# A change to a kernel

A Trainium2 kernel in raw Bass. Each change is traced through the code before it is run; then its result is given, and at the end why.

## The inputs

From the reference program:

~~~python
D_MODEL = 1024
BATCH = 1
SEQ = 512
DEPTH = 1
MOBA_HEADS = 8
MOBA_HEAD_DIM = 64
MOBA_BLOCK = 256
MOBA_TOPK = 3
MOBA_Q_CHUNK = 32
GLA_HEADS = 4
GLA_DK = D_MODEL // 2 // GLA_HEADS
GLA_DV = D_MODEL // GLA_HEADS
GLA_GATE_RANK = 16
GLA_GATE_TAU = 16.0
GLA_CHUNK = 64
T5_BUCKETS = 32
T5_MAX_DIST = 128
D_FF = 4 * D_MODEL
EPS = 1e-6
MOBA_WIDTH = MOBA_HEADS * MOBA_HEAD_DIM
GLA_K_WIDTH = GLA_HEADS * GLA_DK
GLA_V_WIDTH = GLA_HEADS * GLA_DV
IN_SPLIT_SIZES = (MOBA_WIDTH, MOBA_WIDTH, MOBA_WIDTH,
                  GLA_K_WIDTH, GLA_K_WIDTH, GLA_V_WIDTH, GLA_GATE_RANK, GLA_V_WIDTH,
                  D_MODEL, D_MODEL)
IN_SPLIT_POINTS = tuple(sum(IN_SPLIT_SIZES[:i + 1]) for i in range(len(IN_SPLIT_SIZES) - 1))
D_IN = sum(IN_SPLIT_SIZES)
DEPTH_2 = 2
FOX_HEADS = 8
FOX_HEAD_DIM = 64
FOX_WIDTH = FOX_HEADS * FOX_HEAD_DIM
RET_HEADS = 4
RET_HEAD_DIM = 128
RET_WIDTH = RET_HEADS * RET_HEAD_DIM
MIX_WIDTH = FOX_WIDTH + RET_WIDTH
D_FF_2 = 4 * D_MODEL
def setup_inputs(seed=0):
    out = dict(first_inputs(seed))
    for name, value in second_inputs(seed + 1).items():
        if name != "x":
            out[name + "_2"] = value
    return out
def setup_inputs(seed=0):
    import zlib
    import numpy as np
    out = dict(_drawn_inputs(seed))
    spreads = {}
    factors = {'moba_q_norm_g': 8.0,
     'moba_k_norm_g': 8.0,
     'gla_gate_bias': 3.581,
     'gla_out_norm_g': 3.25,
     'ret_gn_g_2': 8.0}
    for name, (base, spread) in spreads.items():
        noise = np.random.default_rng([zlib.crc32(name.encode()), seed]).standard_normal(out[name].shape)
        drawn = base * np.exp(spread * noise) if base else spread * noise
        out[name] = jnp.asarray(drawn.astype(out[name].dtype))
    for name, factor in factors.items():
        out[name] = (out[name] * factor).astype(out[name].dtype)
    return out
~~~

## The kernel

This version passes the check below. Parts that the changes do not touch are left out, as marked.

~~~python
from contextlib import ExitStack
import numpy as np
import concourse.bass as bass
from concourse import mybir
F32 = mybir.dt.float32
F32R = mybir.dt.float32r
U32 = mybir.dt.uint32
ALU = mybir.AluOpType
ACT = mybir.ActivationFunctionType
AX = mybir.AxisListType
KB = 1024
S = 512
# ... lines 13 to 17 left out
WHOLE = slice(0, S)
# ... lines 19 to 48 left out
        self.handle, self.n, self.at = handle, 0, {}
    def up(self, *key, by=1):
        self.n += by
        if Signal.counting:
            assert key not in self.at, key
            self.at[key] = self.n
        assert self.at[key] == self.n, key
        return self.handle, by
    def mark(self, key):
        if Signal.counting:
            self.at[key] = self.n
        assert self.at[key] == self.n, key
    def __getitem__(self, key):
        key = key if isinstance(key, tuple) else (key,)
        return self, (self.at.get(key, 0) if Signal.counting else self.at[key])
class Waits:
    def __init__(self, e):
        self.e, self.past = e, {}
    def wait_ge(self, *events):
        most = {}
        for signal, value in events:
            if value > max(self.past.get(signal, 0), most.get(signal, 0)):
                most[signal] = value
        for signal, value in most.items():
            self.past[signal] = value
            self.e.wait_ge(signal.handle, value)
class Counting:
    def same(self, *args, **kw):
        return self
    matmul = transpose = activation = tensor_tensor = scalar_tensor_tensor = tensor_scalar = same
    tensor_copy = memset = copy_predicated = tensor_tensor_scan = tensor_tensor_reduce = same
# ... lines 80 to 86 stand in the diff
        self.cols(w_in, 1536, 1792)
        self.pair(w_in, 2)
        self.cols(w_in, 1792, 2176)
        self.pair(w_in, 3)
        self.cols(w_in, 2176, 2560)
        self.values(w_in, 2560, 3584)
        self.cols(w_in, 3584, 3600)
        self.cols(w_in, 3600, 4624)
        self.cols(w_in, 4624, 5648)
        self.cols(w_in, 5648, 6672)
        for c in (0, 512):
            self.slab(w_bm, 0, 4, c, c + 512, "B")
        self.gates = len(self.slabs)
        self.cols(w_bg, 0, 1024)
        self.cols(w_out, 0, 1024)
# ... lines 102 to 108 stand in the diff
            self.pair(w_in2[L], 1 - L)
            self.cols(w_in2[L], 1536, 1544)
            self.values(w_in2[L], 1024, 1536)
            self.cols(w_in2[L], 1544, 1672)
            self.pair(w_in2[L], 2)
            self.cols(w_in2[L], 1672, 1928)
            self.pair(w_in2[L], 3)
            self.values(w_in2[L], 2568, 3080)
            self.cols(w_in2[L], 1928, 2568)
            self.cols(w_in2[L], 3080, 3592)
            self.cols(w_out2[L], 0, 1024)
# ... lines 120 to 125 stand in the diff
        nk, ncol = k1 - k0, c1 - c0
        cuts = {"T": [(0, nk, j, min(j + 128, ncol)) for j in range(0, ncol, 128)],
                "V": [(j, j + 2, 0, ncol) for j in range(0, nk, 2)],
                "B": [(0, nk, j, j + 256) for j in range(0, ncol, 256)]}[kind]
        self.pieces += [(len(self.slabs), 0, c) for c in cuts]
        self.slabs.append([(v, nk, ncol, 0)])
    def pair(self, src, j):
        v = src.rearrange("(k p) c -> p k c", p=128)
        self.pieces += [(len(self.slabs), part, (0, 8, 0, 128)) for part in range(2)]
        self.slabs.append([(v[:, :, c:c + 128], 8, 128, o) for o, c in ((0, 128 * j), (1024, 512 + 128 * j))])
    def cols(self, src, c0, c1, k0=0, k1=8):
        for c in range(c0, c1, 256):
            self.slab(src, k0, k1, c, min(c + 256, c1), "T")
    def values(self, src, c0, c1):
        for c in range(c0, c1, 512):
            for k in (0, 4):
                self.slab(src, k, k + 4, c, c + 512, "V")
    def fours(self, src, c0, c1):
        v = src.rearrange("(k p) c -> p k c", p=128)
        for c in range(c0, c1, 256):
            n = len(self.slabs)
            self.sums |= {len(self.pieces) + 1, len(self.pieces) + 2}
            self.pieces += [(n, 0, cut) for cut in ((0, 8, 0, 128), (0, 8, 0, 128), (0, 8, 0, 128), (4, 8, 128, 256))]
            self.slabs.append([(v[:, :, c:c + 256], 8, 256, 0)])
    def width(self, i):
        return self.pieces[i][2][3] - self.pieces[i][2][2]
    def tiles(self, i, stage, wh, wl, u):
        n, part, (k0, k1, c0, c1) = self.pieces[i]
        _, nk, ncol, o = self.slabs[n][part]
        src = stage[n % 2][:, o:o + nk * ncol].rearrange("p (k c) -> p k c", k=nk)[:, k0:k1, c0:c1]
        m, size = c1 - c0, (k1 - k0) * (c1 - c0)
# ... lines 157 to 161 left out
class Walk:
    def __init__(self, weights, own, high=nothing, low=nothing, sums=nothing):
        self.weights, self.own = weights, own
        self.high, self.low, self.sums = high, low, sums
        self.quads, self.rest = 0, []
        self.ring, self.slot, self.freed = [0, 1, 2, 3], {}, [None] * 7
# ... lines 168 to 176 left out
    def widen(self, *key):
        self.mark(*key)
        for u in (4, 5, 6):
            self.freed[u] = key
# ... lines 181 to 185 left out
    def release(self, i):
        self.freed[self.slot[i]] = i
# ... lines 188 to 190 left out
    def ready(self):
        return self.prepared < len(self.weights.pieces) and len(self.ring) > (self.prepared in self.weights.sums)
    def prepare(self, apart=False):
        if not self.ready():
            return None
        pieces = [self.prepared]
        if pieces[0] in self.weights.sums:
            pieces.append(pieces[0] + 1)
        slots = []
        for i in pieces:
            self.prepared += 1
            u = self.slot[i] = self.ring.pop(0)
            slots.append((i, u, self.freed[u]))
        if len(slots) == 2:
            self.sums(*slots)
# ... lines 206 to 213 left out
    def piece(self, ahead=None, more=0):
# ... lines 215 to 219 left out
        while self.prepared < min(i + (ahead or self.ahead) + more, len(self.weights.pieces), most) and self.ready():
# ... lines 221 to 238 left out
    def step(self):
# ... lines 240 to 245 left out
    def finish(self):
        while self.beside:
            self.step()
    def after(self, n, f):
        self.pending.append([n, f])
    def tick(self):
# ... lines 252 to 257 left out
        while self.credit >= 1.0:
            self.credit -= 1.0
            self.step()
    def gemm(self, x, nk, tile, evict, more=0):
        i = self.piece(more=more)
        for c in range(max(1, self.weights.width(i) // 128)):
# ... lines 264 to 335 left out
        for _ in range(n):
            yield
        f()
class Heads:
# ... lines 340 to 343 left out
    def room(self, walk, j):
        while j > 1 and not self.scored[j - 2]:
            walk.step()
# ... lines 347 to 397 left out
def build(nc, xT, w_in, gate_up, w_bm, w_bg, w_out, w_up, w_down, w_in2, w_out2, w_ff1, w_ff2,
          consts, params, out, vrev, cneg):
    ctx = ExitStack()
    with ctx:
        base = -(-nc.sbuf_base // 64) * 64
        def at(name, off_kb, shape, dt=F32):
            return nc.alloc_sbuf_tensor_at(name, shape, dt, offset=base + int(off_kb * KB))
        def signal(name):
            return Signal(ctx.enter_context(nc.semaphore(name)))
        gemm, pe_attn, pe_gla, pe_ret, pe_sum = PE = [
            signal(f"s_pe_{n}") for n in ("gemm", "attention", "gla", "retention", "sum")]
        w_low, vec_x, vec_attn, vec_gla, vec_ret, vec_norm = DVE = [
# ... lines 410 to 426 left out
        def over(*key, of=every):
            return [s[key] for s in of]
        def slot_over(freed):
            if freed is None:
                return []
            return over(*freed) if isinstance(freed, tuple) else [gemm["piece", freed]]
        weights = Weights(w_in, w_bm, w_bg, w_out, w_up, w_down, w_in2, w_out2, w_ff1, w_ff2)
        stage = [at(f"stage{i}", 8 * i, [128, 2048]) for i in range(2)]
# ... lines 435 to 439 left out
        ws = [at(f"ws{i}", 32 + 4 * i, [128, 2, 4, 128]) for i in range(4)]
        ws += [at(f"wxs{i}", 115 + off, [128, 2, 4, 128]) for i, off in enumerate((54, 62, 84))]
# ... lines 442 to 526 left out
        sums = at("x_sums", g0 + 96, [128, 4, 4])
        parking = bass.AP(tensor=vrev.tensor, offset=vrev.offset, ap=[[S, 128], [128 * S, 8], [1, S]])
# ... lines 529 to 536 left out
        def tensor(e):
            on = Waits(e)
            w = Walk(weights, PE)
            w.released = lambda i: gemm.mark(("piece", i))
            free = [[] for _ in range(8)]
            def tile(hi_x, lo_x, ready):
                def step(i, c, b, k, nk, kx=None, tok=WHOLE):
                    kx = k if kx is None else kx
                    _, hi, lo = weights.tiles(i, stage, wh, wl, w.slot[i])
                    cs_ = slice(128 * c, min(128 * c + 128, weights.width(i)))
# ... lines 547 to 553 left out
                    on.wait_ge(w_low[i])
# ... lines 555 to 557 left out
                return step
            def tile_thin(hi_x, lo_x, ready):
                def step(i, b, k):
                    _, hi, lo = weights.tiles(i, stage, wh, wl, w.slot[i])
                    m = weights.width(i)
                    both = wh[w.slot[i]][:, 0:8 * (32 + m)].rearrange("p (k c) -> p k c", k=8)
                    on.wait_ge(w_high[i], w_low[i], *ready(k), *(free[b] if k == 0 else ()))
# ... lines 565 to 568 left out
                return step
            def tile_tok(hi_x, lo_x, ready):
                def step(i, n, b, k, q):
                    _, hi, lo = weights.tiles(i, stage, wh, wl, w.slot[i])
# ... lines 573 to 576 left out
                    on.wait_ge(w_low[i])
# ... lines 578 to 580 left out
                return step
            def product(F, g, p):
                def step(i, name, piece, b, k0, k):
                    u = w.slot[i + piece]
                    _, hi, lo = weights.tiles(i + piece, stage, wh, wl, u)
# ... lines 586 to 600 left out
                    on.wait_ge(w_low[i + piece])
# ... lines 602 to 604 left out
                return step
# ... lines 606 to 656 left out
            def first_scale():
                rms_mean(("rms", 0), vec_norm["sum", 7])
# ... lines 659 to 914 left out
            for L in range(2):
# ... lines 916 to 942 left out
                def first_heads(L=L, a=a, fox=fox):
                    on.wait_ge(vec_attn["sums", L], *free[6])
                    for i in range(4):
                        t = e.transpose(banks[6][:, 8 * i:8 * i + 8], cs[:, 128 * i:128 * i + 128], ident[0:8, 0:8])
                    t.then_inc(*pe_attn.up("sums", L))
# ... lines 948 to 954 left out
                def ev_r(j, L=L, made=made):
                    def evict(i, c, b):
                        w.late[b] = True
                        def second():
# ... lines 959 to 961 left out
                        w.put_off(nothing, second)
# ... lines 963 to 1026 left out
                while not begun:
                    w.step()
                w.pace = 0.66
                for j in range(4):
                    w.gemm("P", 8, Px, frees((act_x, ("ev",))))
                w.finish()
                w.mark("retained", L)
                w.widen("wide", 1 + L)
                N = 2 * L
                Qo = tile(Qhi, Qlo, lambda k: [vec_x["Q", "out", N, k]])
                w.two("Q", Qo, [frees((vec_x, ("ev",)))] * 2)
                w.mark("norm", N)
                norm_tile(N, 0)
                norm_tile(N, 1)
                for j in range(2, 5):
                    w.gemm("Q", 8, Qo, frees((vec_x, ("ev",))), more=int(j == 4))
                    norm_tile(N, j)
                w.mark("hidden", F)
                Pn = last_three(N, F, [frees((act_x, ("up", F)))] * 4)
                for j in ff(F, ALPHA, 4, 5, Pn):
                    if j == 0:
                        w.mark("norm", N + 1)
                    norm_tile(N + 1, j)
            last_three(3, 2, None)
        def landed(i):
            n, part, _ = weights.pieces[i]
            return first_in[0, 1] if n == 0 and part else staged[n % 2][n, len(weights.slabs[n]) - 1 if n else 0]
        def turns_over(a):
            return [vec_attn["y", a, 7], vec_attn["max", a, 31], pe_attn["weighed", a, 7], pe_attn["turned", a, 31]]
        def vector(e):
            on = Waits(e)
            def low(i, u, freed):
# ... lines 1059 to 1064 stand in the diff
                if m > 16:
                    t.then_inc(*w_low.up(i))
                    return
                t.then_inc(*w_low.up("low", i))
# ... lines 1069 to 1086 stand in the diff
                on.wait_ge(high)
                if scale is None:
                    t = e.tensor_tensor(lo, src, hi.bitcast(F32), ALU.subtract)
                else:
                    t = e.scalar_tensor_tensor(out=lo, in0=src, scalar=scale, in1=hi.bitcast(F32),
                                               op0=ALU.mult, op1=ALU.subtract)
                t.then_inc(*vec_x.up(*key))
            class Attention:
                def __init__(self, a, vv_, pS_, PT_, bias_of, bias_in, began):
                    self.a, self.vv, self.pS, self.PT = a, vv_, pS_, PT_
                    self.bias_of, self.bias_in, self.began = bias_of, bias_in, began
                bias = normalise = exponential = weigh = nothing
                def scores(self, n):
                    a, c, width, b, p = self.a, n, 128 * (n % 4 + 1), 4 + n % 2, self.pS[n % 4]
                    on.wait_ge(pe_attn["scores", a, n], *self.bias_in(n),
                               *([pe_attn["turned", a, n - 4]] if n > 3 else self.began(n)))
                    t = e.tensor_tensor_reduce(p[:, 0:width], banks[b][:, 0:width], self.bias_of(n), -1.0, 3.0e38,
                                               ALU.add, ALU.min, nm[:, c:c + 1])
                    t.then_inc(*vec_attn.up("max", a, n))
                def reciprocal(self, n):
                    on.wait_ge(act_attn["exp", self.a, n])
                    e.reciprocal(ri[:, n:n + 1], sm[:, n:n + 1]).then_inc(*vec_attn.up("reciprocal", self.a, n))
                def turn(self, n):
                    a, i = self.a, n % 4
                    hi, lo = (turned(x, i) for x in self.PT)
                    src = banks[6][:, 0:128 * (i + 1)].rearrange("p (j q) -> p j q", j=i + 1)
                    on.wait_ge(act_attn["high", a, n])
                    e.tensor_tensor(lo, src, hi.bitcast(F32), ALU.subtract).then_inc(*vec_attn.up("low", a, n))
                def end(self, h):
                    a = self.a
                    dst = yf[hp(h), :] if a else ym[hp(h), h // 2, :]
                    on.wait_ge(act_attn["y", a, h])
                    e.tensor_tensor(dst, banks[7][0:64, :], dst, ALU.add).then_inc(*vec_attn.up("y", a, h))
# ... lines 1120 to 1122 left out
            def queries_low(a, heads, j, src, scale):
                heads.room(w, j)
                for h in (2 * j, 2 * j + 1):
                    qs, r, other = tiles_of(a, h)[0], hp(h), hp(h + 1)
                    on.wait_ge(act_x["q high", a, h])
                    t = e.scalar_tensor_tensor(out=qs[other, :], in0=src[r, :], scalar=scale, in1=qs[r, :].bitcast(F32),
# ... lines 1129 to 1156 left out
            t5 = bass.AP(tensor=prm[:, :].tensor, offset=V_T5, ap=[[V_END, 33], [1, 8], [0, 16]])
# ... lines 1158 to 1160 left out
            for k in range(11):
# ... lines 1162 to 1166 left out
                if k == 3:
                    on.wait_ge(act_norm["first", 0])
                    e.tensor_copy(accq[:, :], sq[0][:, :]).then_inc(*vec_norm.up("sum", 0))
                elif k > 3:
                    on.wait_ge(act_norm["first", k - 3], vec_norm["sum", k - 4])
                    t = e.tensor_tensor(accq[:, :], accq[:, :], sq[(k - 3) % 2][:, :], ALU.add)
                    t.then_inc(*vec_norm.up("sum", k - 3))
# ... lines 1174 to 1195 left out
            def ev_val(m):
                def evict(i, c, b):
                    on.wait_ge(gemm["tile", i, c], act_norm["rms", 0], act_norm["first", 7], vec_norm["sum", 7])
# ... lines 1199 to 1235 left out
            def ev_thin(dst, *events):
                def evict(i, b):
                    m = weights.width(i)
# ... lines 1239 to 1241 left out
                    e.tensor_tensor(dst, dst, banks[b][0:m, :], ALU.add).then_inc(*vec_x.up("ev", i, 0))
# ... lines 1243 to 1251 left out
            def gates(hd):
# ... lines 1253 to 1255 left out
                t = e.tensor_scalar(tm2[:, :], banks[4][:, :], prm[:, V_GB + hd:V_GB + hd + 1], 0.0, ALU.add, ALU.min)
# ... lines 1257 to 1261 left out
                t = e.tensor_tensor_scan(b16[:, :], rst[:, :], tm1[:, :], 0.0, ALU.mult, ALU.add)
                t.then_inc(*vec_gla.up("scan", hd))
                first, second = (bass.AP(tensor=b16[:, :].tensor, offset=o, ap=[[S, 128], [128, 3]]) for o in (128 + 63, 127))
                on.wait_ge(vec_gla["scan", hd], *([act_gla["e", hd - 1]] if hd else []))
                e.tensor_tensor(gd, first, second, ALU.add).then_inc(*vec_gla.up("g", hd))
                half = bass.AP(tensor=b16[:, :].tensor, offset=0, ap=[[S, 128], [128, 4], [1, 64]])
                end = bass.AP(tensor=b16[:, :].tensor, offset=63, ap=[[S, 128], [128, 4], [0, 64]])
# ... lines 1269 to 1279 left out
            def gla():
# ... lines 1281 to 1286 left out
                gmb = bass.AP(tensor=gmask[:, :].tensor, offset=0, ap=[[128, 128], [0, 4], [1, 128]])
                for hd in range(4):
# ... lines 1289 to 1295 left out
                    for n in range(3):
                        b = 5 - n % 2
                        if n:
                            on.wait_ge(pe_gla["state", hd, n], act_gla["state", hd, n - 1])
                            t = e.tensor_tensor(Sst[:, 4 + n, :], Sst[:, n, :], banks[b][:, 0:256], ALU.add)
# ... lines 1301 to 1314 left out
                    e.tensor_tensor(sq[0][:, :], sq[0][:, :], sq[1][:, :], ALU.add).then_inc(*vec_gla.up("squares", hd))
# ... lines 1316 to 1362 left out
            for j in range(8):
                def ev_bg(i, c, b, j=j):
# ... lines 1365 to 1368 left out
                    e.tensor_tensor(gh[:, j, :], gh[:, j, :], gm[:, j, :], ALU.add).then_inc(*vec_gla.up("mix", j))
                w.gemm("P", 8, nothing, ev_bg)
                split_low(Qhi[:, j, :], Qlo[:, j, :], gh[:, j, :], act_x["Q", "mixed", j], ("Q", "mixed", j))
            for j in range(8):
                def ev_out(i, c, b, j=j):
                    on.wait_ge(gemm["tile", i, c], xr_in["in"], vec_x["Q", "mixed", j])
                    e.tensor_tensor(H[:, j, :], banks[b][:, :], xr[:, j, :], ALU.add).then_inc(*vec_x.up("ev", i, c))
# ... lines 1376 to 1379 left out
                on.wait_ge(act_norm["second", j])
                if j == 0:
                    e.tensor_copy(accq[:, :], sq[0][:, :]).then_inc(*vec_norm.up("sum2", 0))
                else:
                    on.wait_ge(vec_norm["sum2", j - 1])
                    t = e.tensor_tensor(accq[:, :], accq[:, :], sq[j % 2][:, :], ALU.add)
# ... lines 1386 to 1397 left out
            def x_sum(N, m):
                quarter = [[H[:, k:k + 4, sl] for sl in HALVES] for k in (0, 4)]
                one, other, op = {1: (quarter[0][0], quarter[0][1], ALU.subtract),
                                  2: (quarter[1][1], x_sums[0][:, :, :], ALU.add),
# ... lines 1402 to 1404 left out
                on.wait_ge(act_norm["final", N, 7, 1], *({2: [vec_x["T sum", F, 1]], 4: [vec_x["T sum", F, 2]]}.get(m, [])))
                e.tensor_tensor(x_sums[m - 1][:, :, :], one, other, op).then_inc(*vec_x.up("T sum", F, m))
# ... lines 1407 to 1411 left out
            def combined(F, g, p):
                key = (F, g, p)
                def after(i, name, b):
                    o = banks[b][:, 0:256]
                    second = rl[1][:, 256:512]
# ... lines 1417 to 1419 left out
                    if name == "Q5":
                        before = (F, g, 2 * p - 1) if p else (F, g - 1, 7)
                        on.wait_ge(gemm["product", i, name], vec_x["U", F, g, p], act_x["square", *before])
                        e.tensor_tensor(second, o, uu, ALU.add).then_inc(*vec_x.up("V", *key))
                    if name == "Q7":
                        on.wait_ge(gemm["product", i, name], vec_x["V", F, g, p])
                        e.tensor_tensor(second, o, second, ALU.subtract).then_inc(*vec_x.up("c22", *key))
                    if name == "Q3":
                        before = (F, g, 2 * p - 2) if p else (F, g - 1, 6)
                        on.wait_ge(gemm["product", i, name], act_x["square", *before])
                        e.tensor_tensor(rl[0][:, 256:512], o, uu, ALU.add).then_inc(*vec_x.up("c12", *key))
# ... lines 1431 to 1457 left out
            def ev_down(j, scale=None, *events):
                def evict(i, c, b):
                    on.wait_ge(gemm["tile", i, c], *h_over[j])
                    if scale:
                        t = e.scalar_tensor_tensor(out=H[:, j, :], in0=H[:, j, :], scalar=scale, in1=banks[b][:, :],
                                                   op0=ALU.mult, op1=ALU.add)
                    else:
                        t = e.tensor_tensor(H[:, j, :], H[:, j, :], banks[b][:, :], ALU.add)
# ... lines 1466 to 1477 left out
            def norm_tile(N, j):
# ... lines 1479 to 1481 left out
                else:
                    on.wait_ge(*h_over[j], vec_norm["acc", N, j - 1], *([pe_sum["centre", N]] if j > 1 else []))
                    e.tensor_tensor(accq[:, :], accq[:, :], H[:, j, :], ALU.add).then_inc(*vec_norm.up("acc", N, j))
# ... lines 1485 to 1489 left out
            def deviate(N, k, hf, add=True):
# ... lines 1491 to 1494 left out
                if k:
                    squared.append((k, hf))
                    if add and len(squared) > 1:
                        add_squares(N)
            def add_squares(N):
                while squared:
# ... lines 1501 to 1503 left out
                    t = e.tensor_tensor(acc2[:, sl], acc2[:, sl], sq[k % 2][:, sl], ALU.add)
# ... lines 1505 to 1507 left out
            def late(N, j, hf, summed, add):
                sl = HALVES[hf]
                if summed:
                    before = (j - 1, hf) if j > 5 else (7, 0) if hf else (4,)
                    on.wait_ge(vec_x["late", N, j, hf], vec_norm["acc", N, *before])
                    t = e.tensor_tensor(accq[:, sl], accq[:, sl], H[:, j, sl], ALU.add)
                    t.then_inc(*vec_norm.up("acc", N, j, hf))
                deviate(N, j, hf, add)
            def last_three(N, F, scale, nxt, last_wide=False):
# ... lines 1517 to 1519 left out
                def part(p, hf, summed=True, add=True):
                    j, sl, b = 5 + p, HALVES[hf], (low_, high_)[hf][p]
                    on.wait_ge(gemm["half", tail[p], hf], *h_over[j])
                    if scale:
                        t = e.scalar_tensor_tensor(out=H[:, j, sl], in0=H[:, j, sl], scalar=scale, in1=banks[b][:, sl],
                                                   op0=ALU.mult, op1=ALU.add)
                    else:
                        t = e.tensor_tensor(H[:, j, sl], H[:, j, sl], banks[b][:, sl], ALU.add)
# ... lines 1528 to 1532 left out
                    late(N, j, hf, summed, add)
# ... lines 1534 to 1601 left out
                part(1, 1, add=False)
# ... lines 1603 to 1608 left out
                part(2, 1, add=False)
# ... lines 1610 to 1644 left out
            for L in range(2):
# ... lines 1646 to 1663 left out
                e.tensor_scalar(lsb, zf, prm[0:8, V_BF + L:V_BF + L + 1], 0.0, ALU.add, ALU.min).then_inc(
# ... lines 1665 to 1667 left out
                e.memset(one8, 1.0).then_inc(*vec_attn.up("one", L))
                on.wait_ge(vec_attn["one", L])
                t = e.tensor_tensor_scan(cs[:, :], one8, lsg, 0.0, ALU.mult, ALU.add)
                t.then_inc(*vec_attn.up("sums", L))
                on.wait_ge(vec_attn["sums", L])
                e.tensor_scalar(lsb, cs[:, :], -1.0, None, ALU.mult).then_inc(*vec_attn.up("cneg", L))
                def first_heads(L=L, a=a, fox=fox, ph=ph[0]):
                    on.wait_ge(pe_attn["sums", L])
# ... lines 1676 to 1684 left out
                def ev_r(j, L=L, made=made, rotated=rotated, ph=ph[0]):
                    sc = 1.0 if j < 4 else float(128 ** -0.5)
                    def evict(i, c, b):
# ... lines 1688 to 1698 left out
                        def second_half():
# ... lines 1700 to 1703 left out
                            e.tensor_tensor(rdst(j), rdst(j), rb[:, :], ALU.add).then_inc(*vec_x.up("rot", L, j))
# ... lines 1705 to 1712 left out
                def ev_rv(i, n, b, L=L, centred=centred):
                    o = banks[b].rearrange("p (h d) -> p h d", h=4)
                    w.late[b] = n > 0
                    def centre():
                        on.wait_ge(gemm["tile", i, n])
                        e.tensor_reduce(sums[:, n, :], o, AX.X, ALU.add).then_inc(*vec_ret.up("sum", L, n))
                        total = bass.AP(tensor=sums[:, :, :].tensor, offset=4 * n, ap=[[16, 128], [1, 4], [0, 128]])
                        on.wait_ge(vec_ret["sum", L, n], gemm["piece", w.read_by["Q"]])
                        t = e.scalar_tensor_tensor(out=rv[:, n, :].rearrange("p (h d) -> p h d", h=4), in0=total,
                                                   scalar=-1.0 / 128, in1=o, op0=ALU.mult, op1=ALU.add)
# ... lines 1723 to 1772 left out
                while not begun:
                    w.step()
# ... lines 1775 to 1784 left out
                        rg_made[j] = [act_x["ev", i, c]]
                    w.gemm("P", 8, nothing, ev_rg)
                    gate()
                w.finish()
                gate()
                w.mark("retained", L)
                for j in range(4):
                    on.wait_ge(act_ret["sigmoid", L, j], vec_ret["gated", L, j])
                    t = e.tensor_tensor(sg[:, j, :], sg[:, j, :], yr[:, j, :], ALU.mult)
                    t.then_inc(*vec_ret.up("sg", L, j))
                for j in range(4):
                    split_low(Qhi[:, 4 + j, :], Qlo[:, 4 + j, :], sg[:, j, :], act_x["Q", "out", N, 4 + j],
                              ("Q", "out", N, 4 + j))
                w.widen("wide", 1 + L)
                h_over[:] = [[back_in["in", L]] for _ in range(8)]
                w.two("Q", nothing, (ev_down(0, ALPHA), ev_down(1, ALPHA)))
                w.mark("norm", N)
                norm_tile(N, 0)
                norm_tile(N, 1)
                for j in range(2, 5):
                    w.gemm("Q", 8, nothing, ev_down(j, ALPHA), more=int(j == 4))
                    norm_tile(N, j)
                w.mark("hidden", F)
                last_three(N, F, ALPHA, [ev_up(F, 0, j) for j in range(4)])
                for j in ff(F, ALPHA, 4, 5):
                    if j == 0:
                        w.mark("norm", N + 1)
                    norm_tile(N + 1, j)
            last_three(3, 2, None, None)
        def scalar(e):
            on = Waits(e)
            def high(i, u, freed):
# ... lines 1817 to 1823 stand in the diff
            e.dma_start(prm[:, :], params).then_inc(*prm_in.up("in", by=16))
            e.dma_start(cst[:, :], consts[:, 0:256]).then_inc(*cst_in.up("in", by=16))
            e.dma_start(cm2[:, :], consts[:, 256:512]).then_inc(*cm2_in.up("in", by=16))
            e.dma_start(oh[:, :], consts[0:33, C_OH:C_OH + 640]).then_inc(*oh_in.up("in", by=16))
            e.dma_start(gup[:, :], gate_up).then_inc(*gup_in.up("in", by=16))
            e.preload_act_table_set("natural_log_exp_and_others")
            w = Walk(weights, SCA, high=high)
            log_over = []
            h_over = [[] for _ in range(8)]
            def split_high(x, hi, src, key, *events, scale=None):
                on.wait_ge(*events, *([gemm["piece", w.read_by[x]]] if x in w.read_by else []))
                if scale is None:
                    t = e.activation(hi, src, ACT.Copy)
                else:
                    t = e.activation(hi, src, ACT.Copy, scale=scale)
                t.then_inc(*act_x.up(*key))
            class Attention:
                def __init__(self, a, pS_, PT_, began, y_began):
                    self.a, self.pS, self.PT, self.began, self.y_began = a, pS_, PT_, began, y_began
                bias = scores = reciprocal = weigh = nothing
                def normalise(self, n):
                    a, width, p = self.a, 128 * (n % 4 + 1), self.pS[n % 4]
                    on.wait_ge(vec_attn["reciprocal", a, n])
                    t = e.activation(p[:, 0:width], p[:, 0:width], ACT.Copy, scale=ri[:, n:n + 1])
                    t.then_inc(*act_attn.up("norm", a, n))
                def exponential(self, n):
                    a, c, width, p = self.a, n, 128 * (n % 4 + 1), self.pS[n % 4]
                    on.wait_ge(vec_attn["max", a, n])
                    t = e.activation(p[:, 0:width], p[:, 0:width], ACT.Exp, bias=nm[:, c:c + 1], scale=-1.0,
                                     accum_out=sm[:, c:c + 1])
                    t.then_inc(*act_attn.up("exp", a, n))
# ... lines 1855 to 1892 left out
            for k in range(11):
# ... lines 1894 to 1899 left out
                if k >= 0:
                    on.wait_ge(x_in[k // 2]["in"], *([vec_norm["sum", k - 2]] if k > 1 else []))
# ... lines 1902 to 1916 left out
            x_over = [act_norm["first", 7], vec_norm["sum", 7], vec_x["P", 0, 7]]
            def qk_square(m):
                on.wait_ge(vec_x["val", m], vec_norm["qk", m - 2] if m > 1 else vec_norm["sum", 6 + m])
# ... lines 1920 to 2043 left out
            for j in range(8):
# ... lines 2045 to 2049 left out
                e.activation(sq[j % 2][:, :], H[:, j, :], ACT.Square).then_inc(*act_norm.up("second", j))
# ... lines 2051 to 2066 left out
            def x_sum_high(F, m):
                on.wait_ge(vec_x["T sum", F, m])
                t = e.activation(x_high[m - 1][:, :, :], x_sums[m - 1][:, :, :], ACT.Copy)
                t.then_inc(*act_x.up("T high", F, m))
            def combined(F, g, p):
# ... lines 2072 to 2078 left out
                def after(i, name, b):
# ... lines 2080 to 2088 left out
                    if name == "Q3":
                        on.wait_ge(vec_x["c12", F, g, p])
                        second = rl[0][:, 256:512]
                        e.activation(second, second, ACT.Relu).then_inc(*act_x.up("relu", F, g, 2 * p))
# ... lines 2093 to 2224 left out
            for L in range(2):
# ... lines 2226 to 2249 left out
                def first_heads(L=L, a=a, fox=fox, ph=ph):
                    w.beside.append(attention_order(w, fox, Attention(
                        a, fpS, fPT, [cneg_out["out", L], vec_attn["sums", L], *ph[0]], [parked["out", L]])))
# ... lines 2253 to 2257 left out
                def ev_r(j, made=made):
                    def evict(i, c, b):
                        w.late[b] = True
                        def second():
                            made[j] = True
                            w.late[b] = False
                        w.put_off(nothing, second)
# ... lines 2265 to 2316 left out
                while not begun:
                    w.step()
                w.pace = 0.66
                rg_over = []
                for j in range(4):
                    def ev_rg(i, c, b, j=j, rg_over=rg_over, fox_over=fox_over):
                        on.wait_ge(gemm["tile", i, c], *fox_over)
                        e.activation(rg[:, j, :], banks[b][:, :], ACT.Copy).then_inc(*act_x.up("ev", i, c))
                        rg_over.append(act_x["ev", i, c])
                    w.gemm("P", 8, nothing, ev_rg)
                w.finish()
                w.mark("retained", L)
                for j in range(4):
                    on.wait_ge(rg_over[j], *fox_over)
                    e.activation(sg[:, j, :], rg[:, j, :], ACT.Sigmoid).then_inc(*act_ret.up("sigmoid", L, j))
                for j in range(4):
                    split_high("Q", Qhi[:, 4 + j, :], sg[:, j, :], ("Q", "out", N, 4 + j), vec_ret["sg", L, j],
                               *over("retained", L, of=[*PE, *DVE]))
                e.preload_act_table_set("natural_log_exp_and_others")
                w.widen("wide", 1 + L)
                w.two("Q", nothing, (ev_down(0), ev_down(1)))
                w.mark("norm", N)
                norm_tile(N, 0)
                norm_tile(N, 1)
                for j in range(2, 5):
                    w.gemm("Q", 8, nothing, ev_down(j), more=int(j == 4))
                    norm_tile(N, j)
                w.mark("hidden", F)
                last_three(N, F, [ev_up(F, 0, j) for j in range(4)])
                for j in ff(F, 4, 5):
                    if j == 0:
                        w.mark("norm", N + 1)
                    norm_tile(N + 1, j)
            last_three(3, 2, None)
# ... lines 2351 to 2356 stand in the diff
                e.dma_start(Eb[h % 2][:, :], src).then_inc(*E_in[h % 2].up(h, by=16))
            def duplicate(a, j, *events):
                for h in (2 * j, 2 * j + 1):
                    _, kh, kl = tiles_of(a, h)
                    r, other, s = hp(h), hp(h + 1), dup[j % 2][h % 2]
                    on.wait_ge(act_x["k high", a, h], *([pe_attn["scores", a, 8 * j - 9]] if j > 1 else events))
                    e.dma_start(kh[other, :], kh[r, :]).then_inc(*s.up("high", a, h, by=16))
                    on.wait_ge(vec_x["k low", a, h])
                    e.dma_start(kl[other, :], kl[r, :]).then_inc(*s.up("low", a, h, by=16))
            many = bass.AP(tensor=rev[:, :].tensor, offset=0, ap=[[640, 128], [0, 8], [1, 640]])
            on.wait_ge(vec_x["rev", 7])
            e.dma_start(vrev.rearrange("h (a b) c -> (h a) b c", b=8), many).then_inc(*vrev_out.up("out", by=16))
            load_E(0, vrev_out["out"], act_norm["rms", 0], act_norm["rtok"], *x_over)
            load_E(1)
            duplicate(0, 0, *x_over)
            load_E(2, vec_attn["max", 0, 3])
            duplicate(0, 1, *x_over)
            load_E(3, vec_attn["max", 0, 7])
            load_E(4, vec_attn["max", 0, 11])
            duplicate(0, 2)
            load_E(5, vec_attn["max", 0, 15])
            load_E(6, vec_attn["max", 0, 19])
            duplicate(0, 3)
            load_E(7, vec_attn["max", 0, 23])
            for L in range(2):
                a = 1 + L
                def load_cb(h, *events):
                    src = cneg[L][h:h + 1, :]
                    on.wait_ge(cneg_out["out", L], *events)
                    t = e.dma_start(Cb[h % 2][:, :], bass.AP(tensor=src.tensor, offset=src.offset, ap=[[0, 128], [1, S]]))
                    t.then_inc(*Cb_in[h % 2].up(L, h, by=16))
                began = over("layer", L)
                duplicate(a, L, *began)
                duplicate(a, 1 - L, *began)
                on.wait_ge(vec_attn["cneg", L])
                e.dma_start(cneg[L], lsb).then_inc(*cneg_out.up("out", L, by=16))
                load_cb(0, parked["out", L])
                load_cb(1, parked["out", L])
                for n in range(32):
                    h, i, width = n // 4, n % 4, 128 * (n % 4 + 1)
                    if i == 1 and 1 <= h < 7:
                        load_cb(h + 1, pool["bias", L, 4 * h - 1])
                    on.wait_ge(Cb_in[h % 2][L, h], vec_attn["columns", L],
                               vec_attn["max", a, n - 2] if n > 1 else parked["out", L])
                    t = e.tensor_scalar(bi[n % 2][:, 0:width], Cb[h % 2][:, 0:width],
                                        stat[:, 96 + 8 * i + h:97 + 8 * i + h], None, ALU.add)
                    t.then_inc(*pool.up("sum", L, n))
                    on.wait_ge(pool["sum", L, n], vec_x["maskf"])
                    t = e.tensor_tensor(bi[n % 2][:, width - 128:width], bi[n % 2][:, width - 128:width], maskf[:, :],
                                        ALU.add)
# ... lines 2407 to 2412 stand in the diff
            ov = out.rearrange("(k p) t -> p k t", p=128)
            def load_x(k):
                e.dma_start(H[:, 2 * k:2 * k + 2, :], xv[:, 2 * k:2 * k + 2, :]).then_inc(*x_in[k].up("in", by=16))
            for n, slab in enumerate(weights.slabs):
                for part, (v, nk, ncol, o) in enumerate(slab):
                    if n == 0 and part:
                        load_x(0)
                    dst = stage[n % 2][:, o:o + nk * ncol].rearrange("p (k c) -> p k c", k=nk)
                    s = first_in if n == 0 and part else staged[n % 2]
                    on.wait_ge(*([w_high[weights.last[n - 2]], w_low[weights.last[n - 2]]] if n > 1 else []))
                    e.dma_start(dst, v).then_inc(*s.up(n, part, by=16))
                if n == 0:
                    for k in (1, 2, 3):
                        load_x(k)
                if n == weights.gates:
                    on.wait_ge(*over("xr"))
                    e.dma_start(xr[:, :, :], xv).then_inc(*xr_in.up("in", by=16))
                for L in range(2):
                    if n == weights.layers[L] + 4:
                        on.wait_ge(act_norm["final", 1, 7, 1] if L else vec_x["P", 3, 7])
                        e.dma_start(parking, H[:, :, :]).then_inc(*parked.up("out", L, by=16))
                        on.wait_ge(gemm["tail", 1] if L else gemm["layer", 0])
                        e.dma_start(tab[:, :, :], consts[:, C_COS:C_COS + 1024].rearrange("p (a t) -> p a t", a=2)).then_inc(
                            *tab_in.up("in", L, by=16))
                        on.wait_ge(pe_sum["mean", 1, 1] if L else pe_sum["rms", 1])
                        e.dma_start(accq[:, :], consts[:, C_DEC:C_DEC + S]).then_inc(*dec0_in.up("in", L, by=16))
                    if n == weights.layers[L] + 16:
                        on.wait_ge(vec_x["Q", "out", 2 * L, 3], vec_x["rot", L, 7], *turns_over(1 + L))
                        e.dma_start(dec[:, :, :], consts[:, C_DEC + S:C_DEC + 4 * S].rearrange(
                            "p (a t) -> p a t", a=3)).then_inc(*dec_in.up("in", L, by=16))
                        e.dma_start(H[:, :, :], parking).then_inc(*back_in.up("in", L, by=16))
            for k0, n, hf in ((0, 4, 0), (4, 4, 0), (0, 2, 1), (2, 2, 1), (4, 2, 1), (6, 2, 1)):
                sl = HALVES[hf]
                on.wait_ge(*(act_norm["final", 3, k, hf] for k in range(k0, k0 + n)))
# ... lines 2447 to 2453 stand in the diff
                  *dup[0], *dup[1], tab_in, cneg_out, dec_in, dec0_in, parked, back_in, *Cb_in, stored):
            s.n = 0
        block = ctx.enter_context(nc.Block())
        @block.sync
        def _(e):
            sync(e)
        @block.gpsimd
        def _(e):
            gpsimd(e)
        @block.scalar
        def _(e):
            scalar(e)
        @block.vector
        def _(e):
            vector(e)
        @block.tensor
        def _(e):
            tensor(e)
def kernel(**inputs):
    import numpy as _np
    import concourse.bacc as _bacc
    from concourse import mybir as _mybir
    from concourse.bass_utils import run_bass_kernel_spmd as _run
    a = {k: _np.asarray(v) for k, v in inputs.items()}
    def column(v):
        return v.reshape(-1, 128).T
    prm = _np.zeros((128, V_END), _np.float32)
    prm[:, V_G1:V_G1 + 8] = column(a["norm1_g"][0])
    prm[:, V_G2:V_G2 + 8] = column(a["norm2_g"][0])
    for at, name in ((V_MQ, "moba_q_norm_g"), (V_MK, "moba_k_norm_g")):
        prm[0:64, at] = a[name][0]
# ... lines 2485 to 2511 left out
~~~

## The check

Each version is built for the chip and then run in the instruction-level simulator with its race detector on. The run must end, and the outputs must be finite and agree with the reference within bounds. A version can fail by a data race, a semaphore race, a deadlock, NaN or inf, wrong values, a read of memory that it has not written, or a refusal by the build. The simulator fills memory that was never written with NaN and refuses most reads of bytes that still belong to an earlier tile. The race detector takes semaphore waits and drains, with what follows from them, as order. Queue order serves between TensorE's matmuls and transposes, except in the row-tile case below; on another engine it does not order a compute instruction's write after an earlier compute instruction's read, whatever the distance. It also counts as data races, when nothing orders them, two engines on one PSUM bank and 32-partition quadrant, reads included; two matmuls from different row tiles of one tiling mode into one bank and quadrant; and two Pool instructions in which different Q7 cores both read or both write the same 16 partitions, the cores being counted from each operand's start partition. A wait on an engine's compute instruction covers its earlier compute instructions. Most reads of SBUF or PSUM bytes last written under another tensor's name are refused, padding included.

## Change 1, to the kernel above

~~~diff
--- before.py
+++ after.py
@@ -80,7 +80,7 @@
     reciprocal = tensor_reduce = dma_start = preload_act_table_set = then_inc = wait_ge = same
 class Weights:
     def __init__(self, w_in, w_bm, w_bg, w_out, w_up, w_down, w_in2, w_out2, w_ff1, w_ff2):
-        self.slabs, self.pieces, self.sums = [], [], set()
+        self.slabs, self.pieces, self.sums, self.places = [], [], set(), {}
         self.pair(w_in, 0)
         self.values(w_in, 1024, 1536)
         self.pair(w_in, 1)
@@ -102,7 +102,7 @@
         for g in range(4):
             self.cols(w_up, 1024 * g, 1024 * g + 1024)
             self.cols(w_down, 0, 1024, 8 * g, 8 * g + 8)
-        self.layers = []
+        self.layers, self.ends = [], []
         for L in range(2):
             self.layers.append(len(self.slabs))
             self.pair(w_in2[L], L)
@@ -120,6 +120,7 @@
             for g in range(4):
                 (self.cols if g == 0 else self.fours)(w_ff1[L], 1024 * g, 1024 * g + 1024)
                 self.cols(w_ff2[L], 0, 1024, 8 * g, 8 * g + 8)
+            self.ends.append(len(self.slabs))
         self.last = [max(i for i, p in enumerate(self.pieces) if p[0] == n) for n in range(len(self.slabs))]
     def slab(self, src, k0, k1, c0, c1, kind):
         v = src.rearrange("(k p) c -> p k c", p=128)[:, k0:k1, c0:c1]
@@ -1059,6 +1060,7 @@
                 src, hi, lo = weights.tiles(i, stage, wh, wl, u)
                 if i in weights.sums:
                     src = ws[u][:, :, :, :].rearrange("p j k c -> p (j k) c")
+                    on.wait_ge(pool["weights", i if i - 1 in weights.sums else i + 1])
                 on.wait_ge(landed(i), w_high[i], *slot_over(freed))
                 t = e.tensor_tensor(lo, src, hi.bitcast(F32), ALU.subtract)
                 m = weights.width(i)
@@ -1069,18 +1071,7 @@
                 both = wh[u][:, 0:8 * (32 + m)].rearrange("p (k c) -> p k c", k=8)
                 e.memset(both[:, :, m:32].bitcast(F32), 0.0).then_inc(*w_low.up(i))
             def weight_sums(second, third):
-                (i, u, freed), (_, v, freed_v) = second, third
-                n = weights.pieces[i][0]
-                a, b = (stage[n % 2][:, 1024 * j:1024 * j + 1024].rearrange("p (k c) -> p k c", k=4)[:, :, 0:128]
-                        for j in range(2))
-                one, other = (bass.AP(tensor=stage[n % 2][:, :].tensor, offset=o, ap=[[2048, 128], [step, 2], [256, 4], [1, 128]])
-                              for o, step in ((0, 128), (128, 1024)))
-                on.wait_ge(landed(i), *slot_over(freed), *slot_over(freed_v))
-                e.tensor_tensor(ws[u][:, :, :, :], one, other, ALU.add).then_inc(*w_low.up("sum", i))
-                on.wait_ge(w_low["sum", i])
-                e.tensor_tensor(ws[v][:, 0], ws[u][:, 1], a, ALU.add).then_inc(*w_low.up("sum of three", i))
-                on.wait_ge(w_low["sum of three", i])
-                e.tensor_tensor(ws[v][:, 1], ws[v][:, 0], b, ALU.add).then_inc(*w_low.up("sum", i + 1))
+                weights.places[second[0]] = second[1:], third[1:]
             w = Walk(weights, DVE, low=low, sums=weight_sums)
             h_over = [[] for _ in range(8)]
             def split_low(hi, lo, src, high, key, scale=None):
@@ -1817,7 +1808,7 @@
                 src, hi, lo = weights.tiles(i, stage, wh, wl, u)
                 if i in weights.sums:
                     src = ws[u][:, :, :, :].rearrange("p j k c -> p (j k) c")
-                    on.wait_ge(w_low["sum", i], *slot_over(freed))
+                    on.wait_ge(pool["weights", i], *slot_over(freed))
                 else:
                     on.wait_ge(landed(i), *slot_over(freed))
                 e.activation(hi, src, ACT.Copy).then_inc(*w_high.up(i))
@@ -2351,6 +2342,19 @@
         def gpsimd(e):
             on = Waits(e)
             x_over = [act_norm["first", 7], vec_norm["sum", 7], vec_x["P", 0, 7]]
+            def weight_sums(i):
+                (u, freed), (v, freed_v) = weights.places[i]
+                n = weights.pieces[i][0]
+                a, b = (stage[n % 2][:, 1024 * j:1024 * j + 1024].rearrange("p (k c) -> p k c", k=4)[:, :, 0:128]
+                        for j in range(2))
+                one, other = (bass.AP(tensor=stage[n % 2][:, :].tensor, offset=o, ap=[[2048, 128], [step, 2], [256, 4], [1, 128]])
+                              for o, step in ((0, 128), (128, 1024)))
+                on.wait_ge(landed(i), *slot_over(freed), *slot_over(freed_v))
+                e.tensor_tensor(ws[u][:, :, :, :], one, other, ALU.add).then_inc(*pool.up("weights", i))
+                on.wait_ge(pool["weights", i])
+                e.tensor_tensor(ws[v][:, 0], ws[u][:, 1], a, ALU.add).then_inc(*pool.up("sum of three", i))
+                on.wait_ge(pool["sum of three", i])
+                e.tensor_tensor(ws[v][:, 1], ws[v][:, 0], b, ALU.add).then_inc(*pool.up("weights", i + 1))
             def load_E(h, *events):
                 src = bass.AP(tensor=vrev.tensor, offset=vrev.offset + 127 + h * 128 * 640, ap=[[639, 128], [1, S]])
                 on.wait_ge(*events)
@@ -2407,6 +2411,8 @@
                     t.then_inc(*pool.up("bias", L, n))
                     if n in (11, 19):
                         duplicate(a, 2 + n // 16)
+                for i in sorted(i for i in weights.places if weights.layers[L] <= weights.pieces[i][0] < weights.ends[L]):
+                    weight_sums(i)
         def sync(e):
             on = Waits(e)
             xv = xT.rearrange("(k p) t -> p k t", p=128)
@@ -2447,7 +2453,7 @@
                 e.dma_start(ov[:, k0:k0 + n, sl], H[:, k0:k0 + n, sl]).then_inc(*stored.up(k0, hf, by=16))
             on.wait_ge(stored[6, 1])
         Signal.counting = True
-        for program in (sync, gpsimd, scalar, vector, tensor):
+        for program in (vector, scalar, tensor, gpsimd, sync):
             program(Counting())
         Signal.counting = False
         for s in (*every, pool, *staged, first_in, *x_in, prm_in, cst_in, cm2_in, oh_in, gup_in, xr_in, vrev_out, *E_in,
~~~

### Trace

1. Hunks in order.
   - `Weights.__init__`: adds `places = {}`, `ends = []` and one `ends.append` per layer.
   - DVE `low`: a wait on `pool["weights", ...]` for pieces in `sums`.
   - DVE `weight_sums`: three adds, their waits and their `w_low` increments go; it only records `places`.
   - ScalarE `high`: waits `pool["weights", i]` in place of `w_low["sum", i]`.
   - Pool: new `weight_sums(i)`, three adds over `stage[n % 2]`, `ws[u]`, `ws[v]`, incrementing `pool`.
   - Pool: calls it after the 32 bias steps of each layer.
   - Counting order becomes vector, scalar, tensor, gpsimd, sync.

2. Is `places` filled when Pool's program reads it? In the counting pass vector runs first; its `Walk.prepare` calls `self.sums(*slots)` with `(i, u, freed)` triples. `second[1:]` is `(u, freed)`, which matches the unpacking in Pool. In the real pass gpsimd is emitted before vector, but `places` still holds the counting pass's entries. The walk takes slots by `ring.pop(0)` and piece numbers, not by semaphore values, so both passes give the same slots. Counting lookups use `at.get(key, 0)`, so a signal not yet counted gives 0 there and emits nothing. The changed order closes.

3. Which pieces does Pool cover? `fours` is used for g = 1, 2, 3, with four column slabs each: 12 slabs per layer. With p the first piece of a slab, `sums` gets p+1 and p+2. `places` is keyed by p+1 only. The filter `layers[L] <= pieces[i][0] < ends[L]` takes 12 keys for L=0 and 12 for L=1; `ends[L]` is appended after the last `w_ff2` slab of the layer. The first, a middle and the last slab all lie inside. Each key increments `pool` three times: `("weights", p+1)`, `("sum of three", p+1)`, `("weights", p+2)`. All keys are distinct, so the assertion in `up` holds. The increments come in the same program order in both passes.

4. Does the index expression in `low` pick the right event? For i = p+1, `i - 1` = p is not in sums, so it waits `("weights", p+2)`. For i = p+2, `i - 1` is in sums, so it waits `("weights", p+2)` as well. The previous slab's last sums piece is p-2, never p. Both low splits therefore follow all three Pool adds. DVE reads `ws[u]` and both halves of `ws[v]` complete.

5. `high` for p+1 waits the first add, which writes all of `ws[u]`. Pool's second add only reads `ws[u][:, 1]`, so no write meets ScalarE's read. `high` for p+2 waits `("weights", p+2)`, after both halves of `ws[v]`. Closed by those values.

6. Pool's own chain: add 2 reads `ws[u]` after `on.wait_ge(pool["weights", i])`; add 3 reads `ws[v][:, 0]` after the wait on "sum of three". Every operand starts at partition 0 over 128 partitions, so each Q7 core keeps its own 16. The Trainium skill's GPSIMD page says consecutive Pool instructions are no barrier between cores and completion waits are; waits stand here anyway. Are adds of consecutive slabs ordered? The next slab's first write is to a slot that has been freed, taken up in step 8.

7. Can sync overwrite the stage half while Pool reads it? Slab n+2 waits `w_high[last[n]]` and `w_low[last[n]]`. The last piece is p+3. DVE's increment for p+3 comes after its low for p+2, which waited Pool's last add; a wait on DVE's instruction covers its earlier ones. Pool's add 3, the last reader of `b`, is thus before the DMA. The same chain orders Pool's wait on `staged[n % 2]` before the next increment of that semaphore, so no semaphore race arises.

8. Slot reuse: may Pool write `ws[u]` or `ws[v]` while an older reader is busy? Pool waits `slot_over(freed)` for both. For an integer that is `gemm["piece", freed]`, and the products wait `w_low` of the piece (`on.wait_ge(w_low[i + piece])`). That low follows `w_high` and, for a sums piece, Pool's third add. If non-sum pieces held the slot since, each one's low waited the earlier freed event too. ScalarE, DVE and Pool readers are all covered.

9. Wide slots 4 to 6 start with `freed = ("wide", 1 + L)`, so the first piece in each waits over `every`. That list evidently excludes `pool`, as it is named beside it in the reset. Could Pool's bias reads of `Cb` or writes of `bi` overlap `wxs`? The final bias was waited for by DVE's `scores` through `bias_in`, before DVE's mark for "wide". Layouts are left out, but this order covers either case. At the next layer `began = over("layer", L)` precedes Pool's new accesses, and the piece releases order the others.

10. Deadlock? For L=0 Pool sums after bias n = 31. Would DVE block in `low` on a sum before delivering a `max` that Pool needs? The fours follow the whole g = 0 group, far beyond `w.finish()`; prefetch is limited by a ring of at most seven slots. Pool waits for the landed slab and for both slots, exactly the events DVE itself waited before. None needs the current piece's low. L=1 duplicates wait "layer" 1, later than layer 0's twelve groups, so program order agrees. No cycle.

11. Removed `w_low` events "sum" and "sum of three": printed users are `high` (changed) and the deleted code. DVE's removed waits on landed and slots reappear in `low(i)` through `landed(i)`, `w_high[i]` and `slot_over(freed)`. Users in left-out lines cannot be checked.

12. Operand legality: fp32 SBUF inputs and outputs; no PSUM. The widest pattern is `[2048,128],[step,2],[256,4],[1,128]`, three free dimensions, as on DVE. Its largest offset is 128 + 1024 + 768 + 127 = 2047 of 2048, inside stage. The arithmetic is the same fp32 adds in the same order, so values stay. `tensor_tensor` exists in `Counting`.

13. Forecast: no fault emerges. The riskiest access is Pool's late read of `stage` against the next slab's DMA; `on.wait_ge(pool["weights", i if i - 1 in weights.sums else i + 1])` in `low` closes it, together with sync's wait on `w_low[weights.last[n - 2]]`. A pass is expected, with the left-out lines as the remaining doubt.

Verdict before the run: it passes the check (chance of passing: 86 in 100).

### Result

The version passed the check. It also gave the right result on a Trainium2 chip.

## Why change 1 passed

A near version failed with a data race:

~~~text
RaceCondition: Single-core race (core 0)
WRITE(wxl0_60) without proper synchronization with prior op READ(wxs0_69) which is Pool instruction #121, but this WRITE is only synchronized with Pool instructions through #120.
Prior Instruction I-1035 :  PL TensorTensor wait:S[s_pool_bias]>=65 out=[dt.float32@wxs1_70_set:[[1024, 128], [1, 512]]] in=[dt.float32@wxs0_69_set+512:[[1024, 128], [1, 512]], dt.float32@stage0_49_set:[[2048, 128], [256, 4], [1, 128]]] op=AluOpType.add  update:S[s_pool_bias]++1
[cut]
~~~

From that version to this one:

~~~diff
--- before.py
+++ after.py
@@ -1061,4 +1061,5 @@
                 if i in weights.sums:
                     src = ws[u][:, :, :, :].rearrange("p j k c -> p (j k) c")
+                    on.wait_ge(pool["weights", i if i - 1 in weights.sums else i + 1])
                 on.wait_ge(landed(i), w_high[i], *slot_over(freed))
                 t = e.tensor_tensor(lo, src, hi.bitcast(F32), ALU.subtract)
~~~

The weak spot is the low split of the first sums piece of each `fours` slab. Pool's first add writes `ws[u]`; ScalarE's `high` follows on `pool["weights", i]`; then DVE writes `lo` while Pool's second add may still be reading `ws[u][:, 1]`.

The near version's message shows that conflict. Its prior instruction reads `wxs0_69_set+512` and a stage slice and writes `wxs1_70_set`, which is the second add. Its wait `>=65` fits 32 × 2 bias increments plus the first sum. The unsynchronised write is to `wxl0_60`, so those names share bytes, though the `wl` layout is left out. DVE was ordered only through Pool #120, likely the first add, by way of `w_high[i]`.

The added `on.wait_ge(pool["weights", i if i - 1 in weights.sums else i + 1])` makes this split wait for the third add's increment. By the stated check rule, a wait on an engine's compute instruction covers its earlier compute instructions, so #121 is covered. For the second sums piece `w_high[i]` already carried that order. In the old code DVE issued all three sums itself, and `on.wait_ge(w_low["sum of three", i])` stood before `low`.

The trace in hindsight. The forecast was right. Step 4 decided it: both low splits follow all three adds. It treated the wait only as protecting what "DVE reads", and missed that `lo` overwrites bytes the second add reads. Step 13 is wrong to take the stage read as the riskiest access: the one left open without the new wait is the second add's read of `ws[u][:, 1]`. The new wait does order the stage DMA as step 13 says, but is not needed for it. That order stands without the line: sync waits `w_high[weights.last[n - 2]]`, and ScalarE's earlier `high` for p+2 waited `pool["weights", p+2]`. Step 9 rested on left-out `bias_in` and on "evidently excludes"; steps 10 and 11 rested partly on left-out lines. The pass settles those doubts for this run.

To carry over. When a chain of sums moves to another engine, check the consumer's output as well as its inputs: if its output may share bytes with an operand of a later add, it must wait for that add, since a wait on the first sum does not cover it.
